# A change to a kernel

A Trainium2 kernel in raw Bass. Each change is traced through the code before it is run; then its result is given, and at the end why.

## The inputs

From the reference program:

~~~python
D_MODEL = 1024
BATCH = 1
SEQ = 256
DEPTH = 2
MEM_LEN = 256
N_EVEN = (DEPTH + 1) // 2
N_ODD = DEPTH // 2
D_FF = 2816
NORM_EPS = 1e-6
ATTN_BLOCK = 128
RET_HEADS = 4
RET_DK = 128
RET_DV = 128
RET_CHUNK = 128
RET_ROPE_BASE = 10000.0
SSM_HEADS = 8
SSM_HEAD_DIM = 64
SSM_D_INNER = SSM_HEADS * SSM_HEAD_DIM
SSM_D_STATE = 64
SSM_GROUPS = 2
SSM_CONV = 4
SSM_CHUNK = 128
SSM_CONV_DIM = SSM_D_INNER + 2 * SSM_GROUPS * SSM_D_STATE
EVEN_SPLITS = (RET_HEADS * RET_DK, RET_HEADS * RET_DK, RET_HEADS * RET_DV, RET_HEADS * RET_DV, SSM_D_INNER, SSM_CONV_DIM, SSM_HEADS)
EVEN_IN = sum(EVEN_SPLITS)
EVEN_MIX = RET_HEADS * RET_DV + SSM_D_INNER
NSA_HEADS = 8
NSA_KV_HEADS = 2
NSA_HEAD_DIM = 64
NSA_CMP_BLOCK = 32
NSA_CMP_STRIDE = 16
NSA_CMP_HIDDEN = 256
NSA_SEL_BLOCK = 64
NSA_TOPN = 16
NSA_WINDOW = 512
NSA_SEL_QBLOCK = 64
NSA_FORCE_SCORE = 1e6
SWA_HEADS = 8
SWA_KV_HEADS = 2
SWA_HEAD_DIM = 64
SWA_WINDOW = 128
ODD_IN = sum(ODD_SPLITS)
XATTN_HEADS = 4
~~~

The reference program's inputs, by name, type and shape:

~~~text
x: float32 [1, 256, 1024]
mem: float32 [1, 256, 1024]
norm_w: float32 [2, 4, 1024]
final_norm_w: float32 [1024]
mem_norm_w: float32 [1024]
ffn_w_gate: float32 [2, 2, 1024, 2816]
ffn_w_up: float32 [2, 2, 1024, 2816]
ffn_w_down: float32 [2, 2, 2816, 1024]
xattn_wq: float32 [2, 1024, 1024]
xattn_wkv: float32 [2, 1024, 2048]
xattn_wo: float32 [2, 1024, 1024]
even_w_in: float32 [1, 1024, 3336]
even_w_out: float32 [1, 1024, 1024]
ssm_conv_w: float32 [1, 4, 768]
ssm_conv_b: float32 [1, 768]
ssm_dt_bias: float32 [1, 8]
ssm_a_log: float32 [1, 8]
ssm_d: float32 [1, 8]
ssm_norm_w: float32 [1, 512]
odd_w_in: float32 [1, 1024, 2072]
odd_w_out: float32 [1, 1024, 1024]
nsa_cmp_pe: float32 [1, 2, 32, 64]
nsa_cmp_w1: float32 [1, 2, 2048, 256]
nsa_cmp_w2: float32 [1, 2, 256, 64]
swa_sinks: float32 [1, 8]
~~~

## The kernel

This version passes the check below. Parts that the changes do not touch are left out, as marked.

~~~python
from contextlib import ExitStack
import numpy as np
import concourse.bass as bass
from concourse import mybir
F32 = mybir.dt.float32
F32R = mybir.dt.float32r
BF16 = mybir.dt.bfloat16
ALU = mybir.AluOpType
ACT = mybir.ActivationFunctionType
AX = mybir.AxisListType
P = 128
SEQ, MEM, D = 256, 256, 1024
TT = SEQ // P
KT = D // P
DFF = 2816
CW = 256
FJ = DFF // CW
CHUNK = KT * CW
EPS = 1e-6
RING = 3
BIG = 1e30
RET_H, DK = 4, 128
# ... lines 23 to 26 left out
HD, NH = 64, 8
N_CMP, CMP_STRIDE, CMP_BLK = 15, 16, 32
# ... lines 29 to 57 left out
    scale = DK ** -0.5
# ... lines 59 to 78 left out
FFN_CHUNKS = 3 * FJ
# ... lines 80 to 88 left out
    for layer in range(2):
# ... lines 90 to 112 left out
def build(nc, d, out):
    at, n_chunks = chunk_plan()
    ctx = ExitStack()
    with ctx:
        def sb(name, shape, dt=F32):
            return ctx.enter_context(nc.sbuf_tensor(name, shape, dt))
        def sem(name):
            return ctx.enter_context(nc.semaphore(name))
        ps = ctx.enter_context(nc.psum_tensor("ps", [P, 8, 512], F32))
        x = sb("x", [P, TT, D])
        xn = sb("xn", [P, TT, D])
        hT = sb("hT", [P, KT, 2, SEQ], F32R)
        hT_hi, hT_lo = hT[:, :, 0, :], hT[:, :, 1, :]
        memT_hi = sb("memT_hi", [P, KT, MEM], F32R)
        memT_lo = sb("memT_lo", [P, KT, MEM], F32R)
        raw = sb("raw", [P, RING, CHUNK])
        w_hi = sb("w_hi", [P, RING, CHUNK], F32R)
        w_lo = sb("w_lo", [P, RING, CHUNK], F32R)
        xk = sb("xk", [P, KT, MEM])
        xv = sb("xv", [P, TT, D])
        norm_w = sb("norm_w_rows", [P, D])
        consts = sb("consts", [P, CONST_W])
        masks_f = xk[:, 0:3, :].rearrange("p a b -> p (a b)")
        masks = sb("masks", [P, MASK_W], BF16)
        msum = sb("msum", [P, 4])
# ... lines 138 to 143 stand in the diff
        small_w_lo = sb("small_w_lo", [P, SMALL_W], F32R)
        conv_w = sb("conv_w", [P, CONV_W, XT])
        conv_b = sb("conv_b", [P, XT])
        head_rows = sb("head_rows", [P, 4, SSM_H])
# ... lines 148 to 154 left out
        def part(at_, shape):
            size = int(np.prod(shape))
            assert at_ + size <= ARENA, (at_, shape)
            v = arena[:, at_:at_ + size]
            if len(shape) == 1:
                return v
            names = "abcde"[:len(shape)]
            sizes = {k: s for k, s in zip(names[1:], shape[1:])}
            return v.rearrange(f"p ({' '.join(names)}) -> p {' '.join(names)}", **sizes)
# ... lines 164 to 174 left out
        ident = const("ident")
        mem_rows = xv[:, :, :]
        raw_in = [sem(f"raw_in{i}") for i in range(RING)]
        hi_done = sem("hi_done")
        lo_done = sem("lo_done")
        chunks_used = sem("chunks_used")
        small_in = sem("small_in")
        x_in = [sem(f"x_in{t}") for t in range(TT)]
        ident_in = sem("ident_in")
        mem_in = sem("mem_in")
        norm_w_in = sem("norm_w_in")
        out_sent = sem("out_sent")
        consts_made = sem("consts_made")
        small_w_set = sem("small_w_set")
        row_done = sem("row_done")
        smalls_split = sem("smalls_split")
        neg_half_set = sem("neg_half_set")
        sq_done = sem("sq_done")
        rstd_done = sem("rstd_done")
        xn_done = sem("xn_done")
        transposed = sem("transposed")
# ... lines 196 to 202 stand in the diff
        gu_hi_done = sem("gu_hi_done")
        gu_done = sem("gu_done")
        oT_hi_done = sem("oT_hi_done")
        oT_done = sem("oT_done")
        kv_read = sem("kv_read")
        act_step, dve_step, pool_step = sem("act_step"), sem("dve_step"), sem("pool_step")
# ... lines 209 to 218 stand in the diff
            kind = name[0]
            if kind == "even":
                s = name[1]
                col = {"q": 0, "k": 512, "v": 1024, "g": 1536, "z": 2048, "x": 2560}[s[0]] + CW * int(s[1])
# ... lines 223 to 245 left out
        def landed(n):
            return 16 * sum(pieces[m] for m in range(n % RING, n + 1, RING))
        def parts_of(n):
            slot = n % RING
            if n in named and named[n][0] == "odd" and named[n][1][0] == "q":
                src = raw[:, slot, :].rearrange("p (k g i c) -> p k g i c", g=2, i=2, c=HD)
                hi, lo = (w[:, slot, :].rearrange("p (k i g c) -> p k i g c", g=2, i=2, c=HD) for w in (w_hi, w_lo))
                return [(hi[:, :, i, :, :], lo[:, :, i, :, :], src[:, :, :, i, :]) for i in range(2)]
            return [(w_hi[:, slot, :], w_lo[:, slot, :], raw[:, slot, :])]
        def slot_k(n, width):
            return raw[:, n % RING, :].rearrange("p (k c) -> p k c", c=width)
# ... lines 257 to 263 stand in the diff
            xpad = part(0, [XT, SEQ + 3])
            ld = xk[:, :, :].rearrange("p k c -> p (k c)").rearrange("p (t h s) -> p t h s", t=TT, h=SSM_H)
            xbcT = part(1920, [XT, SEQ])
# ... lines 267 to 364 left out
        def small_loads():
            rows = [d["ssm_dt_bias"][0], d["ssm_a_log"][0], d["ssm_d"][0], d["swa_sinks"][0]]
            w_in = {"dt": d["even_w_in"][0][:, EVEN_IN - SSM_H:EVEN_IN], "gate": d["odd_w_in"][0][:, 1280:1304]}
            loads = [(consts[:, P:], d["consts"][:, P:]), (masks_f, d["masks"]),
                     (small_w[:, DT_AT:GATE_AT].rearrange("p (k c) -> p k c", k=KT), w_view(w_in["dt"])),
                     (small_w[:, GATE_AT:GATE_AT + KT * 3 * NH].rearrange("p (k c) -> p k c", k=KT),
                      w_view(w_in["gate"])),
                     (w2[:, 0, :, :], d["nsa_cmp_w2"][0, 0].rearrange("(t p) c -> p t c", p=P)),
                     (w2[:, 1, :, :], d["nsa_cmp_w2"][0, 1].rearrange("(t p) c -> p t c", p=P)),
                     (ssm_nw[:, :], d["ssm_norm_w"][0].partition_broadcast(P))]
            loads += [(head_rows[:, i, :], r.partition_broadcast(P)) for i, r in enumerate(rows)]
            return loads
        def strided_loads():
            loads = [(conv_b[:, :], d["ssm_conv_b"][0].rearrange("(t p) -> p t", p=P))]
            loads += [(conv_w[:, w, :], d["ssm_conv_w"][0, w].rearrange("(t p) -> p t", p=P))
                      for w in range(CONV_W)]
            loads += [(pe_pairs[:, kv, :], d["nsa_cmp_pe"][0, kv].rearrange("(i r) c -> (r c) i", r=2))
                      for kv in range(2)]
            return loads
        SMALL = 16 * (len(small_loads()) + len(strided_loads()))
        @block.sync
        def _(sp):
            def load(n, dst_view, src):
                if n >= RING:
                    sp.wait_ge(lo_done, n - RING + 1)
                sp.dma_start(dst_view, src).then_inc(raw_in[n % RING], 16)
            def named_chunks(first, last):
                for n in range(first, last):
                    if n >= RING:
                        sp.wait_ge(lo_done, n - RING + 1)
                    for (kind, arg), src in pieces_of(named[n]):
                        dst = slot_k(n, arg) if kind == "k" else slot_k(n, CW)[:, :, arg:arg + P]
                        sp.dma_start(dst, src).then_inc(raw_in[n % RING], 16)
            def ffn(layer, which, first=False):
                base = at["ffn", layer, which]
# ... lines 400 to 423 stand in the diff
            for t in range(TT):
                sp.dma_start(x[:, t, :], d["x"][0, t * P:(t + 1) * P, :]).then_inc(x_in[t], 16)
            ffn(0, 0, first=True)
            named_chunks(at["ffn", 0, 0] + FFN_CHUNKS, at["ffn", 0, 1])
            ffn(0, 1)
            named_chunks(at["ffn", 0, 1] + FFN_CHUNKS, at["ffn", 1, 0])
            ffn(1, 0)
            named_chunks(at["ffn", 1, 0] + FFN_CHUNKS, at["ffn", 1, 1])
# ... lines 432 to 438 stand in the diff
        @block.scalar
        def _(act):
            made, steps = [0], [0]
            def step(ins):
                steps[0] += 1
                ins.then_inc(act_step, 1)
                act.wait_ge(act_step, steps[0])
            def hi_upto(limit):
                for n in range(made[0], min(limit, n_chunks)):
                    act.wait_ge(raw_in[n % RING], landed(n))
                    if n >= RING:
                        act.wait_ge(chunks_used, n - RING + 1)
                    for hi, _, src in parts_of(n):
                        ins = nc.scalar.activation(hi, src, ACT.Copy)
                    ins.then_inc(hi_done, 1)
                    made[0] = n + 1
            def squares(v, src, ready, ahead=0, tiles=(0, 1)):
                for t in tiles:
                    if t:
# ... lines 458 to 464 stand in the diff
            def evac_hi(w, dst, tiles=(0, 1)):
                for t in tiles:
# ... lines 467 to 474 stand in the diff
                    if v == 0:
# ... lines 476 to 487 stand in the diff
            def kv_chunk(layer, i):
                act.wait_ge(chunks_used, at["kv", layer, i] + 1)
                pv = ps[:, KV_BANK[layer][i], :].rearrange("p (a c) -> p a c", a=2)
                dst = xk[:, 2 * i:2 * i + 2, :] if i < 4 else xv[:, :, (i - 4) * CW:(i - 3) * CW]
                nc.scalar.activation(dst, pv, ACT.Copy).then_inc(kv_read, 1)
                hi_upto(at["kv", layer, i] + 4)
            def ffn(layer, which):
                f, base = 2 * layer + which, at["ffn", layer, which]
                def gate_out(j, used):
                    act.wait_ge(chunks_used, used)
                    if not isinstance(j, int) or j + f:
# ... lines 499 to 505 stand in the diff
                def up_out(j, used):
                    act.wait_ge(chunks_used, used)
                    if not isinstance(j, int) or j + f:
                        act.wait_ge(up_read, j + f * FJ)
                    nc.scalar.activation(up_lo, ps[:, 2:4, SEQ:], ACT.Copy).then_inc(up_copied, 1)
                def hidden(count, dst):
                    act.wait_ge(mult_done, count)
                    nc.scalar.activation(dst, gu.rearrange("p (k c) -> p k c", k=2),
                                         ACT.Copy).then_inc(gu_hi_done, 1)
                def turn(j, between=lambda c: None):
                    def split(m):
                        act.wait_ge(raw_in[m % RING], (j - 1) * 16 + landed(m))
                        act.wait_ge(chunks_used, (j - 1) * 3 + (m - RING + 1))
                        nc.scalar.activation(w_hi[:, m % RING, :], raw[:, m % RING, :], ACT.Copy).then_inc(hi_done, 1)
                    gate_out(j, j * 3 + base)
                    split(base + 2 + RING)
                    silu(j)
                    between(0)
                    up_out(j, j * 3 + (base + 1))
                    split(base + 3 + RING)
                    between(1)
                    act.wait_ge(chunks_used, j * 3 + (base + 2))
                    hidden(j + (f * FJ + 1), gu_hi)
                    split(base + 4 + RING)
# ... lines 530 to 545 stand in the diff
                silu(FJ - 1)
                up_out(FJ - 1, base + FFN_CHUNKS - 2)
                hidden((f + 1) * FJ, gu_hi_last)
# ... lines 549 to 551 left out
            def cross(layer):
                u = 4 * layer
                wq, wo = at["wq", layer, 0], at["wo", layer, 0]
                def queries_read(i):
                    act.wait_ge(chunks_used, wq + i + 1)
                    nc.scalar.activation(cr.q[:, 2 * i:2 * i + 2, :],
                                         ps[:, i % 3, :].rearrange("p (a c) -> p a c", a=2),
                                         ACT.Copy, scale=XD ** -0.5).then_inc(xs_["q_read"], 1)
# ... lines 560 to 805 left out
        def _(dve):
            made, steps, r = [0], [0], [0]
            V = nc.vector
            def step(ins):
                steps[0] += 1
                ins.then_inc(dve_step, 1)
                dve.wait_ge(dve_step, steps[0])
            def lo_upto(limit):
                for n in range(made[0], min(limit, n_chunks)):
                    dve.wait_ge(hi_done, n + 1)
                    for hi, lo, src in parts_of(n):
                        ins = V.tensor_tensor(lo, src, hi.bitcast(F32), ALU.subtract)
                    ins.then_inc(lo_done, 1)
# ... lines 819 to 855 stand in the diff
                    for h in range(2):
                        if t == 0 or h == 0:
                            dve.wait_ge(row_done, 3 * (r[0] - 1) + 2 * t + h + 1)
# ... lines 859 to 873 stand in the diff
                def product(j):
                    dve.wait_ge(silu_done, j + (f * FJ + 1))
                    dve.wait_ge(up_read, j + (f * FJ + 1))
                    if not isinstance(j, int) or j + f:
                        dve.wait_ge(gu_done, j + f * FJ)
                    V.tensor_tensor(gu, g_act, up.rearrange("p m c -> p (m c)"), ALU.mult).then_inc(mult_done, 1)
                def hidden_lo(j, hi, lo):
                    dve.wait_ge(gu_hi_done, j + (f * FJ + 1))
                    V.tensor_tensor(lo, gu.rearrange("p (k c) -> p k c", k=2), hi.bitcast(F32),
                                    ALU.subtract).then_inc(gu_done, 1)
                def turn(j, between=lambda c: None):
                    def split(m):
                        dve.wait_ge(hi_done, (j - 1) * 3 + (m + 1))
                        V.tensor_tensor(w_lo[:, m % RING, :], raw[:, m % RING, :],
                                        w_hi[:, m % RING, :].bitcast(F32), ALU.subtract).then_inc(lo_done, 1)
                    gate_sum(j)
                    split(base + 2 + RING)
                    between(0)
                    up_sum(j)
                    product(j)
                    split(base + 3 + RING)
                    between(1)
                    hidden_lo(j, gu_hi, gu_lo)
                    split(base + 4 + RING)
                    between(2)
                lo_upto(base + 3)
                gate_sum(0)
                lo_upto(base + 4)
                up_sum(0)
                product(0)
# ... lines 904 to 913 stand in the diff
                up_sum(FJ - 1)
                product(FJ - 1)
# ... lines 916 to 922 stand in the diff
                def maxima(h):
                    dve.wait_ge(xs_["s_mm"], u + h + 1)
                    V.tensor_reduce(cr.nmax[:, 2 * h:2 * h + 2], ps[:, 4 + h, :].rearrange("p (t c) -> p t c", t=2),
                                    axis=AX.X, op=ALU.max, negate=True).then_inc(xs_["nmax"], 1)
                def probabilities(h):
                    dve.wait_ge(xs_["p_exp"], 2 * (u + h + 1))
                    step(V.reciprocal(cr.fac[:, 2 * h:2 * h + 2], cr.rs[:, 2 * h:2 * h + 2]))
                    V.tensor_tensor(cr.p[:, h, :, :], cr.p[:, h, :, :],
                                    cr.fac[:, 2 * h:2 * h + 2].unsqueeze(2).to_broadcast([P, 2, MEM]),
                                    ALU.mult).then_inc(xs_["p_done"], 1)
# ... lines 933 to 936 left out
                    probabilities(h - 1)
                probabilities(XH - 1)
# ... lines 939 to 945 stand in the diff
                if i:
                    dve.wait_ge(es["rot_done"], i)
                pair = ps[:, e % 3, :].rearrange("p (t h i two) -> p t h i two", t=TT, h=2, two=2)
                cosr, sinr = const("cos", TT, 64), const("sin", TT, 64)
                for t in range(TT):
                    c, s = (v[:, t, :].unsqueeze(1).to_broadcast([P, 2, 64]) for v in (cosr, sinr))
                    for r, (which, table) in enumerate(((0, c), (1, s), (0, s), (1, c))):
                        ins = V.tensor_tensor(ev.rot[r][:, t, :, :],
                                              pair[:, t, :, :, which], table, ALU.mult)
                ins.then_inc(es["rot_read"], 1)
# ... lines 956 to 1155 left out
            def compress_in():
                dve.wait_ge(os_["pick_mm"], 1)
                for kv in range(2):
                    pairs = ps[:, 4, kv * 256:(kv + 1) * 256].rearrange("p (g n i) -> p g n i", g=2, i=8)
                    for half in range(2):
                        for g in range(2):
                            ins = V.tensor_tensor(
# ... lines 1163 to 1166 left out
                ins.then_inc(os_["xc_done"], 1)
                dve.wait_ge(os_["xc_hi_done"], 1)
                V.tensor_tensor(od.xc_lo, od.xc.rearrange("p k i g n -> p (k i g n)"), od.xc_hi.bitcast(F32),
                                ALU.subtract).then_inc(os_["xc_lo_done"], 1)
            def mem_rows_done(c):
                if c < 2:
                    norm_rows(1, tiles=(c,))
                else:
# ... lines 1175 to 1181 stand in the diff
            even()
# ... lines 1183 to 1191 stand in the diff
            odd()
# ... lines 1193 to 1199 stand in the diff
        def _(pool):
            G = nc.gpsimd
            steps = [0]
            def step(ins):
                steps[0] += 1
# ... lines 1205 to 1214 stand in the diff
                return G.tensor_tensor(dst, tmp, neg_half[:, 0:width], ALU.pow)
            def norm(v):
                for t in range(TT):
                    pool.wait_ge(sq_done, 4 * v + 2 * t + 2)
                    step(G.tensor_scalar(msq[:, t:t + 1], msum[:, 2 * t:2 * t + 1], msum[:, 2 * t + 1:2 * t + 2], EPS,
# ... lines 1220 to 1227 stand in the diff
                for i in range(4):
                    pool.wait_ge(es["rot_read"], i + 1)
                    a, b, c, e = ev.rot
                    dst = ev.q_rot if i < 2 else ev.k_rot
                    for t in range(TT):
# ... lines 1233 to 1235 left out
                        ins = G.tensor_tensor(dst[:, t, hs, 1, :], r[2], r[3], ALU.add)
                    ins.then_inc(es["rot_done"], 1)
# ... lines 1238 to 1240 left out
                G.tensor_tensor(ev.kz, ev.k_rot[:, 0, :, :, :].rearrange("p h a b -> p h (a b)"),
                                const("zeta").unsqueeze(2).to_broadcast([P, RET_H, P]),
                                ALU.mult).then_inc(es["kz_done"], 1)
# ... lines 1244 to 1246 left out
                G.tensor_tensor(ev.xh[:, 1], ev.xh[:, 1],
                                head_rows[:, 2, :].unsqueeze(2).to_broadcast([P, SSM_H, HP]),
                                ALU.mult).then_inc(es["dx_done"], 1)
# ... lines 1250 to 1253 left out
            def seg_weights(t):
                pool.wait_ge(es["conv_done"], 3)
                pool.wait_ge(es["dta_done"], 1)
# ... lines 1257 to 1263 stand in the diff
            norm(0)
            norm(1)
            pool.wait_ge(small_in, SMALL)
            norm(2)
            even()
            for v in range(3, 10):
                norm(v)
                if v == norm_no(1, 1):
                    pool.wait_ge(hT_done, 4 * SETS["norm", 1, 1] + 4)
                    G.memset(od.kcT, 0.0)
                    G.memset(od.xc_hi_wide[:, 960:].bitcast(F32), 0.0)
                    G.memset(od.xc_lo_wide[:, 960:].bitcast(F32), 0.0).then_inc(os_["zeros_set"], 1)
        @block.tensor
        def _(pe):
            mm = nc.tensor.matmul
# ... lines 1279 to 1282 left out
            def cols(w, n, k, width, lo, hi):
                return w[:, n % RING, k * width + lo:k * width + hi]
            def to_features(n, dst, a_hi, a_lo, tiles=(0, 1), col0=0):
                for m in tiles:
                    lo, hi = col0 + m * P, col0 + (m + 1) * P
                    for k in range(KT):
                        last = product3(dst[:, m * SEQ:(m + 1) * SEQ],
# ... lines 1290 to 1302 stand in the diff
                for t in tiles:
                    ts = slice(t * P, (t + 1) * P)
                    for k in range(KT):
# ... lines 1306 to 1309 left out
            def down(n, a_hi, a_lo, first, final, last_bank=None):
                for t in range(TT):
                    ts = slice(t * P, (t + 1) * P)
                    for h in range(2):
                        if last_bank and t and h:
                            last_bank()
                        for k in range(2):
                            last = product3(ps[:, 4 + 2 * t + h, :], a_hi[:, k, ts], a_lo[:, k, ts],
                                            cols(w_hi, n, k, D, h * 512, (h + 1) * 512),
                                            cols(w_lo, n, k, D, h * 512, (h + 1) * 512),
                                            first and k == 0, final and k == 1)
                        if final and 2 * t + h < 3:
                            last.then_inc(row_done, 1)
# ... lines 1323 to 1355 stand in the diff
                    last = product3(ps[:, 3, 0:SEQ], small_w_hi[:, c0:c0 + P], small_w_lo[:, c0:c0 + P],
                                    hT_hi[:, k, :], hT_lo[:, k, :], k == 0, k == KT - 1)
# ... lines 1358 to 1364 left out
            def ffn(layer, which):
                f, base = 2 * layer + which, at["ffn", layer, which]
# ... lines 1367 to 1384 stand in the diff
                    hidden_down(j + f * FJ, n + 2, first, False)
                turn(1, True)
                with pe.Fori(2, FJ) as j:
# ... lines 1388 to 1727 left out
            def values(r):
# ... lines 1729 to 1737 left out
                for h in range(4):
                    out_ps = ps[64 * (h % 2):64 * (h % 2) + 64, bank, (h // 2) * SEQ:(h // 2 + 1) * SEQ]
                    first = True
                    for w in units:
# ... lines 1742 to 1747 left out
                        first = False
                    if a == 1:
# ... lines 1750 to 1755 stand in the diff
            pe.wait_ge(smalls_split, 1)
            even()
# ... lines 1758 to 1787 left out
~~~

## The check

Each version is built for the chip and then run in the instruction-level simulator with its race detector on. The run must end, and the outputs must be finite and agree with the reference within bounds. A version can fail by a data race, a semaphore race, a deadlock, NaN or inf, wrong values, a read of memory that it has not written, or a refusal by the build. The simulator fills memory that was never written with NaN and refuses most reads of bytes that still belong to an earlier tile.

## Change 1, to the kernel above

~~~diff
--- before.py
+++ after.py
@@ -138,6 +138,8 @@
         msq = sb("msq", [P, 16])
         rstd = sb("rstd", [P, 2])
         neg_half = sb("neg_half", [P, 8])
+        half_rstd = sb("half_rstd", [P, 2])
+        norm_cols = sb("norm_cols", [P, 2 * 4 * KT])
         DT_AT, GATE_AT, SMALL_W = 0, KT * SSM_H, KT * SSM_H + KT * 3 * NH + 120
         small_w = xk[:, :, :].rearrange("p k c -> p (k c)")[:, 1024:1024 + SMALL_W]
         small_w_hi = sb("small_w_hi", [P, SMALL_W], F32R)
@@ -196,7 +198,11 @@
         hT_hi_done = sem("hT_hi_done")
         hT_done = sem("hT_done")
         x_added = sem("x_added")
-        gate_copied, gate_read = sem("gate_copied"), sem("gate_read")
+        gate_copied, gate_read, gate_scaled = sem("gate_copied"), sem("gate_read"), sem("gate_scaled")
+        norm_flat_in, norm_cols_mm, norm_cols_done = sem("norm_flat_in"), sem("norm_cols_mm"), sem("norm_cols_done")
+        first_half_done, cols_hi_done, half_done = sem("first_half_done"), sem("cols_hi_done"), sem("half_done")
+        first_in = sem("first_in")
+        row_mm, row_read = sem("row_mm"), sem("row_read")
         up_copied, up_read = sem("up_copied"), sem("up_read")
         silu_done = sem("silu_done")
         mult_done = sem("mult_done")
@@ -209,10 +215,16 @@
         SETS = {("norm", 0, 0): 0, "mem": 1, ("norm", 0, 1): 2, "mix0": 3, ("norm", 0, 2): 4,
                 ("norm", 0, 3): 5, ("norm", 1, 0): 6, ("norm", 1, 1): 7, ("norm", 1, 2): 8,
                 ("norm", 1, 3): 9}
-        def row_bank(w, t, kh):
-            return 2 * t + kh
         def norm_no(layer, i):
             return 1 + 4 * layer + i if layer or i else 0
+        ROWS = {v: i for i, v in enumerate((1, 2, 3, 6, 7, 9))}
+        HI_SETS = {w: i for i, w in enumerate((SETS["mem"], SETS["norm", 0, 1], SETS["mix0"], SETS["norm", 0, 2],
+                                               SETS["norm", 1, 1], SETS["norm", 1, 2]))}
+        def block_order(w):
+            return [(0, 0), (1, 0), (0, 1), (1, 1)] if w == 0 else [(0, 0), (0, 1), (1, 0), (1, 1)]
+        def norm_col(v, k):
+            c = (v - 1 if v else 0) * KT + k
+            return norm_cols[:, c:c + 1]
         def w_view(ap):
             return ap.rearrange("(k p) c -> p k c", p=P)
         def pieces_of(name):
@@ -257,7 +269,8 @@
         g_act = part(0, [512])
         gu = part(512, [512])
         gate_lo, gate, up_lo, up = (part(1024 + 512 * i, [2, SEQ]) for i in range(4))
-        mem_squares = part(3072, [TT, 2, 512])
+        rstd_row = part(6144, [SEQ])
+        norm_flat = part(6400, [P])[0:2 * 4 * KT, :]
         gu_hi, gu_lo, gu_hi_last, gu_lo_last = (
             arena_r[:, i * 512:(i + 1) * 512].rearrange("p (k c) -> p k c", k=2) for i in range(4))
         class Even:
@@ -400,24 +413,37 @@
                 gate, up = (d[w][layer, which].rearrange("(k p) (j c) -> j p k c", p=P, c=CW)
                             for w in ("ffn_w_gate", "ffn_w_up"))
                 down = d["ffn_w_down"][layer, which].rearrange("(j k p) c -> j p k c", k=2, p=P)
-                load(base, slot_k(base, CW), gate[0])
+                if first:
+                    for kh in range(2):
+                        ks = slice(4 * kh, 4 * kh + 4)
+                        sp.dma_start(slot_k(base, CW)[:, ks, :], gate[0][:, ks, :])\
+                          .then_inc(raw_in[0] if kh else first_in, 16)
+                else:
+                    load(base, slot_k(base, CW), gate[0])
                 load(base + 1, slot_k(base + 1, CW), up[0])
                 def turn(j):
                     for c, (w, width, row) in enumerate(((gate, CW, j + 1), (up, CW, j + 1), (down, D, j))):
                         n = base + 2 + c
-                        if not (first and isinstance(j, int) and c == 0):
+                        if not (first and isinstance(j, int) and j == 0 and c == 0):
                             sp.wait_ge(lo_done, j * 3 + (n - RING + 1))
-                        sp.dma_start(slot_k(n, width), w[bass.ds(row, 1)].rearrange("a p k c -> (a p) k c"))\
+                        sp.dma_start(slot_k(n, width),
+                                     w[bass.ds(row, 1)].rearrange("a p k c -> (a p) k c"))\
                           .then_inc(raw_in[n % RING], 16)
                 if first:
                     turn(0)
+                    turn(1)
                     sp.dma_start(mem_rows, d["mem"][0].rearrange("(t p) c -> p t c", p=P)).then_inc(mem_in, 16)
-                    for dst, src in small_loads():
-                        sp.dma_start(dst, src).then_inc(small_in, 16)
-                    with nc.allow_non_contiguous_dma(reason="a few KB of per-channel columns"):
-                        for dst, src in strided_loads():
+                    tables = small_loads()
+                    for j in range(2, 6):
+                        turn(j)
+                        for dst, src in tables[3 * (j - 2):3 * (j - 1)]:
                             sp.dma_start(dst, src).then_inc(small_in, 16)
-                with sp.Fori(1 if first else 0, FJ - 1) as j:
+                    for j, (a, b) in ((6, (0, 4)), (7, (4, 7))):
+                        turn(j)
+                        with nc.allow_non_contiguous_dma(reason="a few KB of per-channel columns"):
+                            for dst, src in strided_loads()[a:b]:
+                                sp.dma_start(dst, src).then_inc(small_in, 16)
+                with sp.Fori(8 if first else 0, FJ - 1) as j:
                     turn(j)
                 n = base + FFN_CHUNKS - 1
                 load(n, slot_k(n, D), down[FJ - 1])
@@ -432,7 +458,7 @@
             ffn(1, 1)
             for t in range(TT):
                 for h in range(2):
-                    sp.wait_ge(xn_done, 4 * 9 + 2 * t + h + 1)
+                    sp.wait_ge(xn_done, 4 * ROWS[9] + 2 * t + h + 1)
                     hs = slice(h * 512, (h + 1) * 512)
                     sp.dma_start(out[0, t * P:(t + 1) * P, hs], xn[:, t, hs]).then_inc(out_sent, 16)
             sp.wait_ge(out_sent, 2 * 16 * TT)
@@ -458,7 +484,7 @@
                         hi_upto(ahead)
                     for h in range(2):
                         ready(t, h)
-                        squared = ps[:, 2 * t + h, :] if v != 1 else mem_squares[:, t, h, :]
+                        squared = ps[:, 2 * t + h, :] if v in (2, 3, 6, 7, 9) else xn[:, t, h * 512:(h + 1) * 512]
                         nc.scalar.activation(squared, src[:, t, h * 512:(h + 1) * 512], ACT.Square,
                                              scale=D ** -0.5, accum_out=msum[:, 2 * t + h:2 * t + h + 1])\
                           .then_inc(sq_done, 1)
@@ -467,8 +493,15 @@
                     for kh in range(2):
                         act.wait_ge(transposed, 4 * w + 2 * t + kh + 1)
                         nc.scalar.activation(dst[:, 4 * kh:4 * kh + 4, t * P:(t + 1) * P],
-                                             ps[:, row_bank(w, t, kh), :].rearrange("p (k c) -> p k c", c=P),
+                                             ps[:, 2 * t + kh, :].rearrange("p (k c) -> p k c", c=P),
                                              ACT.Copy).then_inc(hT_hi_done, 1)
+            def weighted_hi(v, w, blocks):
+                for t, kh in blocks:
+                    act.wait_ge(transposed, 4 * w + block_order(w).index((t, kh)) + 1)
+                    for k in range(4):
+                        nc.scalar.activation(hT_hi[:, 4 * kh + k, t * P:(t + 1) * P],
+                                             ps[:, 2 * t + kh, k * P:(k + 1) * P], ACT.Copy,
+                                             scale=norm_col(v, 4 * kh + k)).then_inc(cols_hi_done, 1)
             def norm(layer, i, ahead=0):
                 v = norm_no(layer, i)
                 def ready(t, h):
@@ -476,12 +509,25 @@
                         act.wait_ge(x_in[t], 16)
                     else:
                         act.wait_ge(x_added, 4 * (v - 2) + 2 * t + h + 1)
-                squares(v, x, ready, ahead)
                 if v == 0:
-                    evac_hi(0, hT_hi, tiles=(0,))
-                    hi_upto(1)
-                    evac_hi(0, hT_hi, tiles=(1,))
+                    act.wait_ge(norm_cols_mm, 1)
+                    nc.scalar.activation(norm_cols[:, :], ps[:, 4, 0:2 * 4 * KT], ACT.Copy).then_inc(norm_cols_done, 1)
+                    act.wait_ge(norm_cols_done, 1)
+                    weighted_hi(0, 0, block_order(0)[:2])
+                    act.wait_ge(first_in, 16)
+                    nc.scalar.activation(w_hi[:, 0, 0:CHUNK // 2], raw[:, 0, 0:CHUNK // 2],
+                                         ACT.Copy).then_inc(first_half_done, 1)
+                    weighted_hi(0, 0, block_order(0)[2:])
+                    act.wait_ge(raw_in[0], landed(0))
+                    nc.scalar.activation(w_hi[:, 0, CHUNK // 2:], raw[:, 0, CHUNK // 2:], ACT.Copy).then_inc(hi_done, 1)
+                    made[0] = 1
+                    squares(0, x, ready)
+                elif i in (0, 3):
+                    w = SETS["norm", layer, i]
+                    weighted_hi(v, w, block_order(w))
+                    squares(v, x, ready)
                 else:
+                    squares(v, x, ready, ahead)
                     evac_hi(SETS["norm", layer, i], hT_hi)
                 if ("norm", layer, i) in FILL:
                     kv_chunk(*FILL["norm", layer, i])
@@ -499,7 +545,7 @@
                         act.wait_ge(gate_read, j + f * FJ)
                     nc.scalar.activation(gate_lo, ps[:, 0:2, SEQ:], ACT.Copy).then_inc(gate_copied, 1)
                 def silu(j):
-                    act.wait_ge(gate_read, j + (f * FJ + 1))
+                    act.wait_ge(gate_scaled, j + (f * FJ + 1))
                     if not isinstance(j, int) or j + f:
                         act.wait_ge(mult_done, j + f * FJ)
                     nc.scalar.activation(g_act, gate.rearrange("p m c -> p (m c)"), ACT.Silu).then_inc(silu_done, 1)
@@ -530,16 +576,23 @@
                     between(2)
                 hi_upto(base + 3)
                 gate_out(0, base + 1)
+                act.wait_ge(row_mm, f + 1)
+                nc.scalar.activation(rstd_row[:, :], ps[:, 3, 0:SEQ], ACT.Copy).then_inc(row_read, 1)
                 hi_upto(base + 4)
                 silu(0)
                 up_out(0, base + 2)
                 hi_upto(base + 5)
                 hidden(f * FJ + 1, gu_hi)
                 if f == 0:
-                    turn(1, lambda c: c and squares(1, mem_rows, lambda t, h: act.wait_ge(mem_in, 16), tiles=(c - 1,)))
-                    turn(2, small_tables)
-                with act.Fori(1 if f else 3, FJ - 1) as j:
-                    turn(j)
+                    for j in range(1, 4):
+                        turn(j)
+                    turn(4, lambda c: c and squares(1, mem_rows, lambda t, h: act.wait_ge(mem_in, 16), tiles=(c - 1,)))
+                    for j in range(5, 9):
+                        turn(j)
+                    turn(9, small_tables)
+                else:
+                    with act.Fori(1, FJ - 1) as j:
+                        turn(j)
                 made[0] = base + FFN_CHUNKS - 1
                 gate_out(FJ - 1, base + FFN_CHUNKS - 3)
                 hi_upto(base + FFN_CHUNKS)
@@ -819,37 +872,42 @@
                     made[0] = n + 1
             def norm_rows(v, ahead=0, tiles=(0, 1)):
                 src = mem_rows if v == 1 else x
-                dve.wait_ge(norm_w_in, 16 * (v + 1))
+                dve.wait_ge(norm_w_in, 16 * (ROWS[v] + 1))
                 for t in tiles:
                     if t:
                         lo_upto(ahead)
                     dve.wait_ge(rstd_done, 2 * v + t + 1)
-                    if v == 1 or v == 2:
-                        dve.wait_ge(transposed, 4 * (v - 1) + 2 * t + 2)
+                    if v == 2:
+                        dve.wait_ge(transposed, 4 * SETS["mem"] + 2 * t + 2)
                     for h in range(2):
                         hs = slice(h * 512, (h + 1) * 512)
                         V.scalar_tensor_tensor(xn[:, t, hs], src[:, t, hs], rstd[:, t:t + 1], norm_w[:, hs],
                                                ALU.mult, ALU.mult).then_inc(xn_done, 1)
+            def weighted_lo(v, w, f, blocks):
+                for t, kh in blocks:
+                    b = block_order(w).index((t, kh))
+                    dve.wait_ge(cols_hi_done, 16 * f + 4 * b + 4)
+                    for k in range(4):
+                        ks, ts = 4 * kh + k, slice(t * P, (t + 1) * P)
+                        ins = V.scalar_tensor_tensor(hT_lo[:, ks, ts], ps[:, 2 * t + kh, k * P:(k + 1) * P],
+                                                     norm_col(v, ks), hT_hi[:, ks, ts].bitcast(F32),
+                                                     ALU.mult, ALU.subtract)
+                    ins.then_inc(hT_done, 1)
             def evac_lo(w, hi, lo, tiles=(0, 1)):
                 for t in tiles:
                     for kh in range(2):
-                        dve.wait_ge(hT_hi_done, 4 * w + 2 * t + kh + 1)
+                        dve.wait_ge(hT_hi_done, 4 * HI_SETS[w] + 2 * t + kh + 1)
                         ks, ts = slice(4 * kh, 4 * kh + 4), slice(t * P, (t + 1) * P)
-                        V.tensor_tensor(lo[:, ks, ts], ps[:, row_bank(w, t, kh), :].rearrange("p (k c) -> p k c", c=P),
+                        V.tensor_tensor(lo[:, ks, ts], ps[:, 2 * t + kh, :].rearrange("p (k c) -> p k c", c=P),
                                         hi[:, ks, ts].bitcast(F32), ALU.subtract).then_inc(hT_done, 1)
             def norm(layer, i, ahead=0):
                 norm_rows(norm_no(layer, i), ahead)
-                if layer == 0 and i == 0:
-                    evac_lo(0, hT_hi, hT_lo, tiles=(0,))
-                    lo_upto(1)
-                    evac_lo(0, hT_hi, hT_lo, tiles=(1,))
-                else:
-                    evac_lo(SETS["norm", layer, i], hT_hi, hT_lo)
+                evac_lo(SETS["norm", layer, i], hT_hi, hT_lo)
             def oT_lo(count, k0, bank):
                 dve.wait_ge(oT_hi_done, count)
                 V.tensor_tensor(hT_lo[:, k0:k0 + 2, :], ps[:, bank, :].rearrange("p (a c) -> p a c", a=2),
                                 hT_hi[:, k0:k0 + 2, :].bitcast(F32), ALU.subtract).then_inc(oT_done, 1)
-            def add_residual(last_chunk, coef, norm=None):
+            def add_residual(last_chunk, coef, norm=None, next_ffn=None):
                 r[0] += 1
                 lo_upto(last_chunk + 2)
                 for t in range(TT):
@@ -859,15 +917,25 @@
                         else:
                             dve.wait_ge(chunks_used, last_chunk + 1)
                         xs = x[:, t, h * 512:(h + 1) * 512]
-                        V.scalar_tensor_tensor(xs, ps[:, 4 + 2 * t + h, :], coef, xs,
+                        by = coef if isinstance(coef, float) else coef[:, t:t + 1]
+                        V.scalar_tensor_tensor(xs, ps[:, 4 + 2 * t + h, :], by, xs,
                                                ALU.mult, ALU.add).then_inc(x_added, 1)
                         if t == 0 and h == 0 and norm in FILL:
                             lo_upto(last_chunk + 3)
+                        if next_ffn is not None and t + h:
+                            layer, i = norm[1], norm[2]
+                            blocks = {(0, 1): [(0, 0)], (1, 0): [(0, 1)], (1, 1): [(1, 0), (1, 1)]}[t, h]
+                            weighted_lo(norm_no(layer, i), SETS[norm], next_ffn, blocks)
             def ffn(layer, which):
                 f, base = 2 * layer + which, at["ffn", layer, which]
                 def gate_sum(j):
                     dve.wait_ge(gate_copied, j + (f * FJ + 1))
                     V.tensor_tensor(gate, gate_lo, ps[:, 0:2, 0:SEQ], ALU.add).then_inc(gate_read, 1)
+                    if isinstance(j, int) and j == 0:
+                        dve.wait_ge(row_read, f + 1)
+                    dve.wait_ge(gate_read, j + (f * FJ + 1))
+                    V.tensor_tensor(gate, gate, rstd_row[:, :].unsqueeze(1).to_broadcast([P, 2, SEQ]),
+                                    ALU.mult).then_inc(gate_scaled, 1)
                 def up_sum(j):
                     dve.wait_ge(up_copied, j + (f * FJ + 1))
                     V.tensor_tensor(up, up_lo, ps[:, 2:4, 0:SEQ], ALU.add).then_inc(up_read, 1)
@@ -904,10 +972,15 @@
                 lo_upto(base + 5)
                 hidden_lo(0, gu_hi, gu_lo)
                 if f == 0:
-                    turn(1)
-                    turn(2, mem_rows_done)
-                with dve.Fori(1 if f else 3, FJ - 1) as j:
-                    turn(j)
+                    for j in range(1, 5):
+                        turn(j)
+                    turn(5, lambda c: c < 2 and mem_rows_done(c))
+                    for j in range(6, 9):
+                        turn(j)
+                    turn(9, lambda c: c == 2 and mem_rows_done(c))
+                else:
+                    with dve.Fori(1, FJ - 1) as j:
+                        turn(j)
                 made[0] = base + FFN_CHUNKS - 1
                 gate_sum(FJ - 1)
                 lo_upto(base + FFN_CHUNKS)
@@ -916,7 +989,9 @@
                 hidden_lo(FJ - 1, gu_hi_last, gu_lo_last)
                 if f == 0:
                     evac_lo(SETS["mem"], memT_hi, memT_lo)
-                add_residual(base + FFN_CHUNKS - 1, 0.5, ("norm", layer + which, 1 - which))
+                dve.wait_ge(half_done, 2 * f + 2)
+                add_residual(base + FFN_CHUNKS - 1, half_rstd, ("norm", layer + which, 1 - which),
+                             f + 1 if f == 1 else None)
             def cross(layer):
                 u = 4 * layer
                 wq, wo = at["wq", layer, 0], at["wo", layer, 0]
@@ -939,7 +1014,7 @@
                 lo_upto(wq + 6)
                 for h in range(XH):
                     oT_lo(OT_BASE[f"cross{layer}"] + h + 1, 2 * h, h)
-                add_residual(wo + 3, 1.0, ("norm", layer, 3))
+                add_residual(wo + 3, 1.0, ("norm", layer, 3), 2 * layer + 1)
             def rotate(e, i):
                 E = at["even", "x0"]
                 dve.wait_ge(chunks_used, E + e + 1)
@@ -1175,7 +1250,7 @@
                     dve.wait_ge(consts_made, 1)
                     V.tensor_tensor(small_w_lo[:, :], small_w, small_w_hi[:, :].bitcast(F32),
                                     ALU.subtract).then_inc(smalls_split, 1)
-            norm(0, 0)
+            weighted_lo(0, 0, 0, block_order(0))
             ffn(0, 0)
             norm(0, 1)
             lo_upto(at["even", "x0"] + 3)
@@ -1183,9 +1258,7 @@
             norm(0, 2, ahead=at["wq", 0, 0] + 1)
             lo_upto(at["wq", 0, 0] + 3)
             cross(0)
-            norm(0, 3)
             ffn(0, 1)
-            norm(1, 0)
             ffn(1, 0)
             norm(1, 1)
             lo_upto(at["odd", ODD_ORDER[0]] + 3)
@@ -1193,7 +1266,6 @@
             norm(1, 2, ahead=at["wq", 1, 0] + 1)
             lo_upto(at["wq", 1, 0] + 3)
             cross(1)
-            norm(1, 3)
             ffn(1, 1)
             norm_rows(9)
         @block.gpsimd
@@ -1205,10 +1277,10 @@
                 ins.then_inc(pool_step, 1)
                 pool.wait_ge(pool_step, steps[0])
             def load_norm_w(v):
-                if v:
-                    pool.wait_ge(xn_done, 4 * v)
+                if ROWS[v]:
+                    pool.wait_ge(xn_done, 4 * ROWS[v])
                 src = d["mem_norm_w"] if v == 1 else d["final_norm_w"] if v == 9 else \
-                    d["norm_w"][(v - 1) // 4, (v - 1) % 4] if v else d["norm_w"][0, 0]
+                    d["norm_w"][(v - 1) // 4, (v - 1) % 4]
                 pool.dma_start(norm_w[:, :], src.partition_broadcast(P)).then_inc(norm_w_in, 16)
             def inv_rms(dst, tmp, src, width, count):
                 step(G.tensor_scalar(tmp, src, 1.0 / count, EPS, ALU.mult, ALU.add))
@@ -1220,8 +1292,12 @@
                                          ALU.add, ALU.add))
                     G.tensor_tensor(rstd[:, t:t + 1], msq[:, t:t + 1], neg_half[:, 0:1],
                                     ALU.pow).then_inc(rstd_done, 1)
-                if v < 9:
-                    load_norm_w(v + 1)
+                if v in (0, 4, 5, 8):
+                    pool.wait_ge(rstd_done, 2 * v + 2)
+                    G.tensor_scalar(half_rstd[:, :], rstd[:, :], 0.5, None, ALU.mult).then_inc(half_done, 2)
+                later = [u for u in ROWS if ROWS[u] == sum(r <= v for r in ROWS)]
+                if later and (v == 0 or v in ROWS):
+                    load_norm_w(later[0])
             def even():
                 pool.wait_ge(x_added, 4)
                 G.memset(ev.xpad[:, :, 0:CONV_W - 1], 0.0).then_inc(es["xpad_zero"], 1)
@@ -1257,7 +1333,7 @@
                 for h in range(SSM_H):
                     G.tensor_scalar(ev.ld[:, t, h, :], const("after"),
                                     ev.dta[:, 8 * t + h:8 * t + h + 1], None, ALU.mult).then_inc(es["ld_done"], 1)
-            load_norm_w(0)
+            pool.dma_start(norm_flat[:, :], d["norm_w"].rearrange("l i (k p) -> (l i k) p", p=P)).then_inc(norm_flat_in, 16)
             G.memset(neg_half[:, :], -0.5).then_inc(neg_half_set, 1)
             pool.wait_ge(neg_half_set, 1)
             G.memset(small_w[:, SMALL_W - 120:], 0.0).then_inc(small_w_set, 1)
@@ -1290,13 +1366,15 @@
                                         cols(w_hi, n, k, CW, lo, hi), cols(w_lo, n, k, CW, lo, hi),
                                         a_hi[:, k, :], a_lo[:, k, :], k == 0, k == KT - 1)
                 return last
-            def to_features_wide(n, bank0):
+            def wide_hi(n, bank0, tiles=(0, 1), ks=range(KT)):
+                for m in tiles:
+                    for k in ks:
+                        mm(ps[:, bank0 + m, :], cols(w_hi, n, k, CW, m * P, (m + 1) * P),
+                           hT[:, k, :, :].rearrange("p a c -> p (a c)"), start=k == 0, stop=False)
+            def wide_lo(n, bank0):
                 for m in range(2):
-                    lo, hi = m * P, (m + 1) * P
                     for k in range(KT):
-                        mm(ps[:, bank0 + m, :], cols(w_hi, n, k, CW, lo, hi),
-                           hT[:, k, :, :].rearrange("p a c -> p (a c)"), start=k == 0, stop=False)
-                        last = mm(ps[:, bank0 + m, SEQ:], cols(w_lo, n, k, CW, lo, hi), hT[:, k, 0, :],
+                        last = mm(ps[:, bank0 + m, SEQ:], cols(w_lo, n, k, CW, m * P, (m + 1) * P), hT[:, k, 0, :],
                                   start=False, stop=k == KT - 1)
                 return last
             def to_tokens(n, dst, width, a_hi, a_lo, col0=0, tiles=(0, 1)):
@@ -1323,33 +1401,39 @@
                 return last
             def used(ins):
                 return ins.then_inc(chunks_used, 1)
-            def transposes(w, ready, tiles=(0, 1)):
-                for t in tiles:
-                    for kh in range(2):
-                        ready(t, kh)
-                        for k in range(4):
-                            c = (4 * kh + k) * P
-                            last = nc.tensor.transpose(ps[:, row_bank(w, t, kh), k * P:(k + 1) * P],
-                                                       xn[:, t, c:c + P], ident)
-                        last.then_inc(transposed, 1)
+            def transposes(w, ready, src=xn):
+                for t, kh in block_order(w):
+                    ready(t, kh)
+                    for k in range(4):
+                        c = (4 * kh + k) * P
+                        last = nc.tensor.transpose(ps[:, 2 * t + kh, k * P:(k + 1) * P],
+                                                   src[:, t, c:c + P], ident)
+                    last.then_inc(transposed, 1)
             def mem_turned():
                 pe.wait_ge(gate_read, FJ)
                 pe.wait_ge(up_read, FJ)
-                transposes(SETS["mem"], lambda t, kh: pe.wait_ge(xn_done, 8))
+                transposes(SETS["mem"], lambda t, kh: pe.wait_ge(xn_done, 4 * ROWS[1] + 2 * t + kh + 1))
             def norm(v, key):
                 def ready(t, kh):
-                    pe.wait_ge(xn_done, 4 * v + 2 * t + kh + 1)
+                    if v in ROWS:
+                        pe.wait_ge(xn_done, 4 * ROWS[v] + 2 * t + kh + 1)
+                    elif v:
+                        pe.wait_ge(x_added, 4 * (v - 2) + 2 * t + kh + 1)
+                    else:
+                        pe.wait_ge(x_in[t], 16)
                     if v == 2:
                         pe.wait_ge(hT_done, 4 * SETS["mem"] + 2 * t + kh + 1)
+                src = xn if v in ROWS else x
                 if key in FILL:
                     layer, i = FILL[key]
                     pe.wait_ge(x_added, 4 * (v - 2) + 1)
                     kv_half(layer, i, 0)
-                    transposes(SETS[key], ready)
+                    transposes(SETS[key], ready, src)
                     used(kv_half(layer, i, 1))
                 else:
-                    transposes(SETS[key], ready)
-                pe.wait_ge(hT_done, 4 * SETS[key] + 4)
+                    transposes(SETS[key], ready, src)
+                if v in ROWS:
+                    pe.wait_ge(hT_done, 4 * SETS[key] + 4)
             def small_features(w0, width):
                 for k in range(KT):
                     c0 = w0 + k * width
@@ -1367,18 +1451,41 @@
                 def hidden_down(j, n, first, final):
                     pe.wait_ge(gu_done, j)
                     used(down(n, gu_hi_last if final else gu_hi, gu_lo_last if final else gu_lo, first, final))
+                w, v = SETS["norm", layer, 3 * which], norm_no(layer, 3 * which)
+                pe.wait_ge(hT_done, 4 * w + (3 if f else 2))
+                if f:
+                    pe.wait_ge(hi_done, base + 1)
+                else:
+                    pe.wait_ge(first_half_done, 1)
+                wide_hi(base, 0, ks=range(4))
+                pe.wait_ge(hT_done, 4 * w + 4)
+                pe.wait_ge(hi_done, base + 1)
+                wide_hi(base, 0, ks=range(4, KT))
                 pe.wait_ge(lo_done, base + 1)
-                used(to_features_wide(base, 0))
+                used(wide_lo(base, 0))
+                pe.wait_ge(rstd_done, 2 * v + 2)
+                for t in range(TT):
+                    last = mm(ps[:, 3, t * P:(t + 1) * P], rstd[:, t:t + 1].to_broadcast([P, P]), ident,
+                              start=True, stop=True)
+                last.then_inc(row_mm, 1)
+                pe.wait_ge(hi_done, base + 2)
+                wide_hi(base + 1, 2, tiles=(0,))
+                pe.wait_ge(row_read, f + 1)
+                wide_hi(base + 1, 2, tiles=(1,))
                 pe.wait_ge(lo_done, base + 2)
-                used(to_features_wide(base + 1, 2))
+                used(wide_lo(base + 1, 2))
                 def turn(j, first):
                     n = base + 2
                     pe.wait_ge(gate_read, j + f * FJ)
+                    pe.wait_ge(hi_done, j * 3 + (n + 1 - 3))
+                    wide_hi(n, 0)
                     pe.wait_ge(lo_done, j * 3 + (n + 1 - 3))
-                    used(to_features_wide(n, 0))
+                    used(wide_lo(n, 0))
                     pe.wait_ge(up_read, j + f * FJ)
+                    pe.wait_ge(hi_done, j * 3 + (n + 2 - 3))
+                    wide_hi(n + 1, 2)
                     pe.wait_ge(lo_done, j * 3 + (n + 2 - 3))
-                    used(to_features_wide(n + 1, 2))
+                    used(wide_lo(n + 1, 2))
                     pe.wait_ge(lo_done, j * 3 + (n + 3 - 3))
                     if first and 0 < f < 3:
                         pe.wait_ge(kv_read, 8 + f)
@@ -1750,6 +1857,9 @@
                         last = mm(out_ps, od.vc[0:N_CMP, g, :], od.pcT[0:N_CMP, 4 * g + h, :], start=False, stop=True)
                 last.then_inc(os_["pv_mm"], 1)
             pe.wait_ge(ident_in, 16)
+            pe.wait_ge(norm_flat_in, 16)
+            nc.tensor.transpose(ps[:, 4, 0:2 * 4 * KT], norm_flat[:, :], ident[0:2 * 4 * KT, 0:2 * 4 * KT])\
+              .then_inc(norm_cols_mm, 1)
             norm(0, ("norm", 0, 0))
             ffn(0, 0)
             norm(2, ("norm", 0, 1))
~~~

### Trace

1. Hunks, in order.
- SBUF: `half_rstd`, `norm_cols` added.
- Semaphores: `gate_scaled`, `cols_hi_done`, `first_half_done`, `first_in`, `row_mm`, `row_read`, `half_done` and the `norm_*` ones added.
- `row_bank` goes and its formula is written inline; `ROWS`, `HI_SETS`, `block_order`, `norm_col` arrive.
- Arena: `mem_squares` goes; `rstd_row` at 6144 and `norm_flat` at 6400 arrive.
- Sync: chunk 0 is loaded in halves; table loads are spread over turns 2 to 7; the loop starts at 8; the output wait is renumbered.
- Scalar: some squares go to `xn`; `weighted_hi`; the split of chunk 0; `rstd_row` read from bank 3; unrolled turns.
- Vector: `weighted_lo`, residuals by `half_rstd`, gate scaled by `rstd_row`.
- Pool: `half_rstd`, norm weights only for `ROWS`, the `norm_flat` load.
- Tensor: `wide_hi`/`wide_lo`, transposes of `x`, the row matmul, the `norm_w` transpose into bank 4.

2. Norm columns. Pool loads `norm_flat` as 64 rows (2·4·8) of 128. PE waits `norm_flat_in` 16 and `ident_in` 16, then transposes to `ps[:, 4, 0:64]`. ACT waits `norm_cols_mm`, copies, and waits `norm_cols_done`. `norm_col(4, k)` is column 24+k, which is row (0·4+3)·8+k, and v=5 gives 32+k. DVE reads the columns only after `cols_hi_done`, which ACT raises later. The columns agree.

3. Chunk 0. The first half lands on `first_in`, the second on `raw_in[0]`. The halves are k 0..3 and k 4..7, elements 0..1023 and 1024..2047, as ACT splits them. `hi_done` rises once for the chunk and `made[0] = 1` follows. SP's `turn(1)` at c=0 now waits `lo_done` 3+(2-2)=3, since `j == 0` is in the exemption. That protects slot 2, which chunk 2 occupied. The counts close.

4. Bank use in the first norm and FFN. PE's `transposes(0, ...)` runs over `block_order(0)`, which is (0,0), (1,0), (0,1), (1,1), and writes `ps[:, 2 * t + kh, ...]`. The banks in order are 0, 2, 1, 3.

ACT reads the first two blocks, `weighted_hi(0, 0, block_order(0)[:2])`: banks 0 and 2. It then splits the first half of chunk 0 with `.then_inc(first_half_done, 1)`. Only after that does it issue `weighted_hi(0, 0, block_order(0)[2:])`, which reads banks 1 and 3.

DVE's `weighted_lo(0, 0, 0, block_order(0))` waits `cols_hi_done` at 4, 8, 12, 16 and reads banks 0, 2, 1, 3, raising `hT_done` after each.

5. When does PE next write these banks? For v=0 `norm` no longer waits `hT_done` at the end, because of `if v in ROWS`. In `ffn(0, 0)` w=0 and f=0, so `pe.wait_ge(hT_done, 4 * w + (3 if f else 2))` is a wait for 2, and `pe.wait_ge(first_half_done, 1)` follows. Then comes `wide_hi(base, 0, ks=range(4))` with the default `tiles=(0, 1)`.

Its output is `ps[:, bank0 + m, :]`: bank 0 for m=0 and bank 1 for m=1, 512 columns each, with `start=k == 0`.

Are the operands ready? `hT` k 0..3 for both token tiles is complete at `hT_done` 2, and `w_hi` k 0..3 at `first_half_done`. They are. Is the output free? Bank 0 held block (0,0), which both engines have finished. Bank 1 holds block (0,1), the third in the order, whose DVE read raises `hT_done` to 3.

6. Could another wait order bank 1? `first_half_done` is raised by ACT before ACT issues its bank 1 reads. `hT_done` 2 needs only `cols_hi_done` 8. The wait for `hT_done` 4 stands after this `wide_hi`, before `ks=range(4, KT)`. PE's queue order covers only its own transposes. So nothing separates the m=1 matmuls on bank 1 from ACT's four scaled copies of `ps[:, 1, ...]` or from DVE's `scalar_tensor_tensor` over the same bytes.

The Trainium skill's PSUM page says that engines touching one bank and quadrant at once raise a collision, without arbitration, and must be guarded by semaphore. Here the bytes themselves overlap, with a write against pending reads.

7. Schedule. When PE is released, ACT is starting on blocks (0,1) and (1,1). PE does four 512-column matmuls into bank 0, then enters bank 1. ACT may have finished its part by then on some timing, and DVE may too, but no semaphore says so. If PE is early, `hT_hi` for k 4..7 also takes partial products in place of transposed x. A detector working on ordering finds the pair whatever the timing.

8. The same place for f=1..3. Order (0,0), (0,1), (1,0), (1,1) is banks 0, 1, 2, 3; the wait is 4w+3, so banks 0 to 2 are read and k 0..3 is complete for both tiles. Banks 0 and 1 are free. The fault belongs to f=0 alone, where the block order was changed.

9. Row of rstd. PE waits `rstd_done` 2v+2 and writes bank 3 after `hT_done` 4w+4. Its product is rstd[j] in every row. Bank 2 is written next, and bank 3 only after `row_read`. ACT's `row_read` precedes the next squares, whose `sq_done` gates Pool's rewrite of `rstd`, so that buffer closes. `rstd_row` is read by DVE after `row_read` f+1.

10. `half_rstd`. v = 0, 4, 5, 8 add 2 each; the waits are 2f+2 = 2, 4, 6, 8. Pool waits `rstd_done` before reading `rstd`. The overview names compute increments of 1 while this one is 2; whether the builder takes it is not shown, so no fault is claimed.

11. `xn` as scratch. Squares for v=1 write `xn` before `rstd_done` releases `norm_rows(1)`. Squares for v=4 follow ACT's `transposed` waits of the earlier sets. PE transposes `x` for v=0, so nothing reads `xn` then.

12. Renumbering. `ROWS` gives 0..5; the load after v=3 is u=6 with a wait for `xn_done` 12, after v=1, 2, 3. The output waits 4·5+1..4. `weighted_lo` after residual (0,1), (1,0), (1,1) needs `x_added` 1 to 4 in step, so DVE does not block itself: block (0,0) needs only the first increment. Table slices of three over turns 2 to 5 cover the 11 small loads, and 4+3 covers the 7 strided ones.

13. Weighing. The bank 1 conflict in the first FFN is met almost at once, follows from printed lines, and has no ordering edge on any schedule. Wrong values could come with it, but the detector should speak first. The increment of 2 is a small possible build refusal. The forecast is a data race on PSUM bank 1, between `wide_hi(base, 0, ks=range(4))` and the reads of block (0,1).

Verdict before the run: it fails with a data race (chance of passing: 4 in 100).

### Result

The version failed with a data race.

~~~text
PsumBankConflict: PSUM bank conflict (core 0): PE WRITE(ps) and the earlier Activation READ(ps) both use PSUM bank 1, partitions 0-31, and nothing orders them: the earlier instruction is Activation instruction #15 and engine PE is only synchronized with Activation instructions through #11.
Prior Instruction I-442 : ACT Activation out=[dt.float32r@hT_set+3584:[[4096, 128], [1, 128]]] in=[dt.float32@ps_set+896:[[4096, 128], [1, 128]], 0, dt.float32@norm_cols_set+7:[[64, 128], [1, 1]], 0] func=ActivationFunctionType.Copy  update:S[cols_hi_done]++1
Current Instruction I-3026 :  PE Matmult out=[dt.float32@ps_set+512:[[4096, 128], [1, 512]]] in=[dt.float32r@hT_set:[[4096, 128], [1, 512]], dt.float32r@w_hi_set+128:[[6144, 128], [1, 128]]] start_tensor_calc=True stop_tensor_calc=False tile_size=(128, 128) tile_position=(0, 0) 
~~~

## Trying a fix

Steps 5 and 6 found this: the PE write at `ps_set+512` is `wide_hi` for m=1, k=0, and Activation #15, reading `ps_set+896`, is block (0,1), k=7, both in bank 1. A repair must hold tile 1 until `hT_done` 4; tile 0 may start early.

~~~diff
--- before.py
+++ after.py
@@ -1458,7 +1458,9 @@
                 else:
                     pe.wait_ge(first_half_done, 1)
-                wide_hi(base, 0, ks=range(4))
+                wide_hi(base, 0, tiles=(0, 1) if f else (0,), ks=range(4))
                 pe.wait_ge(hT_done, 4 * w + 4)
                 pe.wait_ge(hi_done, base + 1)
+                if f == 0:
+                    wide_hi(base, 0, tiles=(1,), ks=range(4))
                 wide_hi(base, 0, ks=range(4, KT))
                 pe.wait_ge(lo_done, base + 1)
~~~

For f=0 the early matmuls touch only bank 0, whose readers finished before `hT_done` 2. Bank 1 starts after `hT_done` 4, so after the copies and subtractions on it; each bank still sees k from 0 to 7 with one `start`. No count changes and no wait cycle appears. The remaining risk is a second fault in this wide change, such as the reuse of `xn` or `rstd_row`, that the early stop hid. Chance of passing: 77 in 100.

The patched version passed the check.

The run confirms that the hold on tile 1 removes the reported conflict; the patched version was not run on a chip. It cures the fault. "A repair must hold tile 1 until `hT_done` 4" is too strict: block (0,1) is third, so `hT_done` 3 already frees bank 1. Given up is the early start of four tile-1 matmuls at f=0. The change's other hunks were not tested alone.

## Why change 1 failed

The deciding rule is the Trainium skill's PSUM page: two engines must not access one bank and quadrant at once, and the hardware does not arbitrate. Before the change, PE's `norm` ended with `pe.wait_ge(hT_done, 4 * SETS[key] + 4)` for every set, so no FFN matmul was issued until all four blocks had been read.

A chip could raise `PSUM_COLLISION` and give wrong data when the accesses overlap, or overwrite unread bytes.

The trace in hindsight. The forecast before the run was right, and steps 4 to 6 decided it. DVE's read of the same bank, also named in step 6, is likewise unordered in the code, but the message does not report it; the patch orders it too.

Step 10 left the increment of 2 on `half_done` open. The patched version keeps it, so build and simulator accept it; that settles nothing for a chip.

To carry over. When a wait for all reads of several PSUM banks is replaced by a wait for a partial count, list which banks the counted reads, or any other wait, free and compare that with every bank the released matmuls write, not only with the operands they read.
